# A change to a kernel

A Trainium2 kernel in raw Bass. Each change is traced through the code before it is run; then its result is given, and at the end why.

## The inputs

From the reference program:

~~~python
D_MODEL = 1024
BATCH = 1
SEQ = 512
DEPTH = 1
DEC_BATCH = 8
DEC_SEQ = 4
PAST_LEN = 2048
PAGE_SIZE = 128
D_MIX = D_MODEL
NSA_WIDTH = D_MIX // 2
GM_WIDTH = D_MIX - NSA_WIDTH
HEAD_DIM = 64
N_HEADS = NSA_WIDTH // HEAD_DIM
N_KV = 2
HPG = N_HEADS // N_KV
KV_WIDTH = N_KV * HEAD_DIM
L_BLK = 64
N_SEL = 16
WINDOW = 512
WIN_QBLK = 128
SEL_QBLK = 16
CMP_HIDDEN = 2 * HEAD_DIM
GM_DIM = 64
GM_GROUPS = GM_WIDTH // GM_DIM
CHUNK = 128
N_EGROUPS = 4
EXPERTS_PER_GROUP = 4
N_EXPERTS = N_EGROUPS * EXPERTS_PER_GROUP
TOP_K = 2
EXPERT_HIDDEN = 512
N_PROJ = NSA_WIDTH + 6 * KV_WIDTH + 3 * N_HEADS + 2 * GM_WIDTH
EPS = 1e-6
NEG_INF = -1e30
kernel_name = 'hymba_gmlp_nsa_hmoe_step'
~~~

The reference program's inputs, by name, type and shape:

~~~text
x_prompt: float32 [1, 512, 1024]
x_sample: float32 [8, 4, 1024]
cache_cmp_kv: float32 [1, 160, 128, 2, 2, 64]
cache_sel_kv: float32 [1, 160, 128, 2, 2, 64]
state_win_kv: float32 [1, 8, 512, 2, 2, 64]
page_table: int32 [8, 16]
norm1_g: float32 [1, 1024]
w_in: float32 [1, 1024, 2328]
pe_cmp: float32 [1, 2, 64, 64]
w_cmp1: float32 [1, 2, 4096, 128]
w_cmp2: float32 [1, 2, 128, 64]
gm_ln_g: float32 [1, 8, 64]
gm_ln_b: float32 [1, 8, 64]
w_spatial: float32 [1, 8, 128, 128]
b_spatial: float32 [1, 8, 128]
out_norm_g: float32 [1, 1024]
w_out: float32 [1, 1024, 1024]
norm2_g: float32 [1, 1024]
w_router_group: float32 [1, 1024, 4]
b_router_group: float32 [1, 4]
w_router_expert: float32 [1, 1024, 16]
b_router_expert: float32 [1, 16]
w_gate_e: float32 [1, 16, 1024, 512]
w_up_e: float32 [1, 16, 1024, 512]
w_down_e: float32 [1, 16, 512, 1024]
final_norm_g: float32 [1024]
~~~

## The kernel

This version passes the check below. Parts that the changes do not touch are left out, as marked.

~~~python
from contextlib import ExitStack
import numpy as np
import concourse.bass as bass
from concourse import mybir
F32 = mybir.dt.float32
I32 = mybir.dt.int32
U32 = mybir.dt.uint32
ALU = mybir.AluOpType
ACT = mybir.ActivationFunctionType
AX = mybir.AxisListType.X
P = 128
D = 1024
# ... lines 13 to 15 left out
NS = NB * NT
TOK = SEQ + NS
PT = SEQ // P
TILES = PT + 1
ROWS = [P] * PT + [NS]
# ... lines 21 to 28 left out
W = 512
GM = 8
# ... lines 31 to 119 left out
    earlier = (i[None, :] < i[:, None]).astype(np.float32).reshape(1, -1)
    return c, alibi, np.repeat(earlier, P, 0)
def hybrid_layer(nc, t, o):
    scratch_h2 = nc.dram_tensor("h2_rows", (TOK, D), F32, kind="Internal").ap()
    scratch_x3 = nc.dram_tensor("x3_rows", (TOK + CAP, D), F32, kind="Internal").ap()
    with ExitStack() as ctx:
# ... lines 126 to 128 left out
        def sem(name):
            if name not in sems:
                sems[name] = ctx.enter_context(nc.semaphore(name))
            return sems[name]
# ... lines 133 to 147 left out
        vcp = sb("vcp", [P, W])
# ... lines 149 to 168 left out
        pb = [ctx.enter_context(nc.psum_tensor(f"pb{i}", [P, 512], F32)) for i in range(8)]
# ... lines 170 to 173 left out
        ug = ugr[:, :].rearrange("p (i n) -> p i n", i=TILES)
        vn = vnr[:, :].rearrange("p (i n) -> p i n", i=TILES)
        ov = vn
# ... lines 177 to 188 left out
        wst = tabs[:, 1024:2048].rearrange("p (g n) -> p g n", g=GM)
        lsq = tabs[:, 2048:2560]
        wss = tabs[0:NS, 2560:2816].rearrange("p (g n) -> p g n", g=GM)
        bst = tabs[:, 2816:2824]
# ... lines 193 to 280 left out
        LAST = len(groups) - 1
        AFTER_SCORES = {5: [("turned", 0, 0)], 6: [("turned", 0, 2)], 19: [("turned", 1, 0)], 20: [("turned", 1, 2)]}
        AFTER_ALL = {0: [("selected", 0, 0)], 1: [("selected", 0, 1)], 2: [("selected", 0, 2)], 3: [("selected", 0, 3)],
                     5: [("turned", 0, 1)], 6: [("turned", 0, 3)], 7: [("values", 0, 0)],
                     8: [("small", 1, 0), ("window", 1, 0)], 10: [("importance", 1, 0)], 11: [("window_turned", 1, 0)],
# ... lines 286 to 294 left out
        def _(sp):
            def load(dst, src, name):
                sp.dma_start(dst, src).then_inc(sem(name), 16)
# ... lines 298 to 322 left out
            load(bst, t["bs_t"], "gm_in")
# ... lines 324 to 353 left out
            def x_rows(i, name):
                load(x2[0:ROWS[i], i, :], t["x"][i * P:i * P + ROWS[i], :], name)
# ... lines 356 to 415 left out
            for i in range(TILES):
                load(x2[0:ROWS[i], i, :], scratch_x3[i * P:i * P + ROWS[i], :], "x3_in%d" % i)
            for i in range(TILES):
                sp.wait_ge(sem("out_ready"), i + 1)
                dst = o[0][i * P:(i + 1) * P, :] if i < PT else o[1]
                sp.dma_start(dst, x2[0:ROWS[i], i, :]).then_inc(sem("stored"), 16)
            sp.wait_ge(sem("stored"), 16 * TILES)
        @block.tensor
        def _(te):
            def mm(out, lhsT, rhs, start=True, stop=True):
                return nc.tensor.matmul(out, lhsT, rhs, start=start, stop=stop)
# ... lines 427 to 491 left out
            def turned(n):
                nb, i = divmod(n, TILES)
                rows = ROWS[i]
# ... lines 495 to 499 left out
                for m in range(turn[nb]):
                    if nb == BLK_Q:
                        src = stg[0:rows, n % 2, 128 * m:128 * m + 128]
                    elif nb == BLK_KC:
                        src = stk[0:rows, i % 4, 128 * m:128 * m + 128] if m < 2 else kvn[0:rows, i, 0:128]
                    else:
                        src = kvn[0:rows, i, 256:384]
                    ins = nc.tensor.transpose(bank[:, 128 * m:128 * m + rows], src, ident[0:rows, 0:rows])
# ... lines 508 to 533 left out
            def window_turned(hf):
                te.wait_ge(sem("pw_ready"), hf + 1)
                te.wait_ge(sem("ptc_out"), hf + 1)
                for m in range(4):
                    nc.tensor.transpose(pb[STREAM][:, 128 * m:128 * m + 128], pwin[:, 128 * m:128 * m + 128], ident)
                te.wait_ge(sem("imp_out"), hf + 1)
                nc.tensor.transpose(pb[SMALL][0:32, 0:128], pwin[:, WIN:WINW], ident).then_inc(sem("win_turned"), 1)
# ... lines 541 to 580 left out
                    ins = mm(out[r, 256:384], ptcs[:, r], kvn[0:32, PT, 128:256], False, True)
                ins.then_inc(sem("samp_pv"), 1)
            def sampled(piece, hf, m):
                if piece == "small":
                    small_scores(hf)
                elif piece == "window":
                    window_scores(hf)
                elif piece == "importance":
                    importance(hf)
                elif piece == "window_turned":
                    window_turned(hf)
                elif piece == "selected":
                    selected_scores(hf, m)
                elif piece == "turned":
                    selected_turned(hf, m)
                else:
                    sampled_values(hf)
            def compressed_scores(c):
                if c == 0:
                    te.wait_ge(sem("pcomp_ready"), 2)
                else:
                    te.wait_ge(sem("pct_out"), 1)
                for k in range(2):
                    at = (2 * c + k) * P
                    out = pb[7][:, 64 * k:64 * k + 64].rearrange("p (g h n) -> p h g n", g=G, h=HPG)
                    for h in range(HPG):
                        ins = mm(out[:, h], qT[:, h, at:at + P], kcp[:, :])
                ins.then_inc(sem("pcs_mm"), 1)
            def compressed_turned(c):
                te.wait_ge(sem("pcp_ready"), c + 1)
# ... lines 611 to 617 stand in the diff
                ins.then_inc(sem("pcv_mm"), 1)
            def scores(s):
                i, b, hs = groups[s]
                n = P * (i + 1)
                if s == 0:
                    te.wait_ge(sem("gm_done"), 1)
                else:
                    te.wait_ge(sem("biased"), units_before[s])
                kt = (ksT, kwT)[b]
                for h in hs:
                    for g in range(G):
                        at = (h - hs[0]) * n
                        ins = mm(pb[g][:, at:at + n], qT[rows_of(g), h, i * P:i * P + P], kt[rows_of(g), 0:n])
                ins.then_inc(sem("score_mm"), 1)
            def turn_probs(s):
# ... lines 633 to 639 stand in the diff
                    for k in range(len(hs)):
                        for m in range(i + 1):
                            at = P * (m * len(hs) + k)
                            ins = nc.tensor.transpose(pb[4 + g][:, at:at + P],
                                                      prob[s % 3][:, g, n * k + P * m:n * k + P * m + P], ident)
                    ins.then_inc(sem("pt_mm"), 1)
            def values(s):
                i, b, hs = groups[s]
                for g in range(G):
                    te.wait_ge(sem("pt_out%d" % g), s + 1)
                pair = 2 * i + b
                if hs[0] == 0:
                    te.wait_ge(sem("pcv_ready"), 4)
                    if pair >= 1:
                        te.wait_ge(sem("oT_ready"), pair)
                n = P * len(hs)
                for m in range(i + 1):
                    for g in range(G):
                        col = 128 + 256 * b + 64 * g
                        ins = mm(pb[6][rows_of(g), P * hs[0]:P * hs[0] + n], kvn[:, m, col:col + 64],
                                 pts[s % 2][:, g, n * m:n * m + n], m == 0, m == i)
                ins.then_inc(sem("pv_mm"), 1)
            def turn_results(pair):
                te.wait_ge(sem("oT_ready"), pair + 1)
                if pair >= 1:
                    te.wait_ge(sem("combined"), pair)
                for h in range(HPG):
                    ins = nc.tensor.transpose(pb[7][:, P * h:P * h + P], oT[:, P * h:P * h + P], ident)
                ins.then_inc(sem("o_turned"), 1)
            project(0)
# ... lines 670 to 691 left out
            compress(1)
            for n in range(2 * TILES, 3 * TILES):
                project(n)
                if n > 2 * TILES:
                    turned(n - 1)
            turned(3 * TILES - 1)
            compress(2)
            for n in range(3 * TILES, 4 * TILES):
                project(n)
            compress(3)
            project(4 * TILES)
            compress_last()
            te.wait_ge(sem("turn_out"), 3 * TILES)
            te.wait_ge(sem("hrep_ready"), 1)
            for g in range(G):
                mm(pb[4][64 * g:64 * g + 64, 0:PBLK], w2[:, 0, :], hp[:, 0, PBLK * g:PBLK * (g + 1)])
            for half in range(2):
                ins = mm(pb[4][64 * half:64 * half + 64, 64:128], hrep, w2[:, 1, :])
            ins.then_inc(sem("comp_mm"), 1)
            project(4 * TILES + 1)
            small_scores(0)
            compressed_scores(0)
            window_scores(0)
            project(4 * TILES + 2)
            compressed_turned(0)
            importance(0)
            project(4 * TILES + 3)
            compressed_scores(1)
            project(4 * TILES + 4)
            te.wait_ge(sem("proj_out"), 5 * TILES)
# ... lines 722 to 732 stand in the diff
                rows = ROWS[i]
                te.wait_ge(sem("mix_ready"), r + 1)
                if r == 0:
                    te.wait_ge(sem("biased"), units_before[LAST + 1])
                else:
                    te.wait_ge(sem("mixT_ready"), 8 * r)
                for k in range(KD):
                    src = (ov, ug)[k // 4][0:rows, i, P * (k % 4):P * (k % 4) + P]
                    ins = nc.tensor.transpose(pb[k // 4][:, P * (k % 4):P * (k % 4) + rows], src,
                                              ident[0:rows, 0:rows])
                ins.then_inc(sem("mix_used"), 1)
            wo = ring[:, 4:6, :].rearrange("p s n -> p (s n)").rearrange("p (k n) -> p k n", k=KD)
            def out_product(r, n):
                i = ORDER[r]
                if n == 0:
                    te.wait_ge(sem("mixT_ready"), 8 * (r + 1))
                    for half in range(2):
                        te.wait_ge(sem("ring_in%d" % (4 + half)), WOUT_LOADS[half])
                    after(te, "x2_ready", 2 * r if r and ORDER[r - 1] == PT else 2 * r - 1)
                else:
                    after(te, "x2_ready", 2 * r)
                if i == PT:
                    for k in range(KD):
                        for q in range(4):
                            ins = mm(pb[4][NS * q:NS * q + NS, 0:256], mixT[r % 2][:, k, 0:NS],
                                     wo[:, k, 256 * q:256 * q + 256], k == 0, k == KD - 1)
                            if k == KD - 1 and q % 2:
                                ins.then_inc(sem("out_mm"), 1)
                    return
                for k in range(KD):
                    ins = mm(pb[4 + n][:, :], mixT[r % 2][:, k, :], wo[:, k, W * n:W * n + W], k == 0, k == KD - 1)
                ins.then_inc(sem("out_mm"), 1)
            def rows_in_columns(r, h):
                i = ORDER[r]
                rows = ROWS[i]
# ... lines 768 to 776 left out
            def router(r):
                rows = ROWS[ORDER[r]]
# ... lines 779 to 781 left out
                    te.wait_ge(sem("router_ready"), 1)
                else:
                    te.wait_ge(sem("logit_out"), r)
                for k in range(KD):
                    ins = mm(pb[7][0:rows, 0:24], h2T[:, k, 0:rows], wrg[:, k, :], k == 0, k == KD - 1)
                ins.then_inc(sem("logit_mm"), 1)
            oh = rt[:, 188:268].rearrange("p (i e) -> p i e", e=E)
            run = rt[:, 268:284]
            def positions(r):
                te.wait_ge(sem("onehot_ready"), r + 1)
                after(te, "in_slot", r)
                if r:
                    mm(pb[6][:, E * r:E * r + E], ones, run, True, False)
                ins = mm(pb[6][:, E * r:E * r + E], cst[:, C_TRI:C_TRI + P], oh[:, r, :], r == 0, True)
                if r == PT:
                    mm(pb[6][:, 96:96 + E], ones, run, True, False)
                    ins = mm(pb[6][:, 96:96 + E], ones, oh[:, r, :], False, True)
                ins.then_inc(sem("pos_mm"), 1)
            def tokens_in_slots(r, first=0):
                te.wait_ge(sem("in_slot"), first + r + 1)
                rows = ROWS[ORDER[r]]
                for k in range(2):
                    ins = mm(pb[1][0:CAP, 0:E], in_slot[0:rows, r, k, 0:CAP],
                             slot_of[0:rows, r, k, 0, :], r == 0 and k == 0, r == PT and k == 1)
                if r == PT:
                    ins.then_inc(sem("slot_mm"), 1)
            def weights_in_slots():
                for r in range(TILES):
                    rows = ROWS[ORDER[r]]
                    for k in range(2):
                        ins = mm(pb[7][0:CAP, 128:128 + E], in_slot[0:rows, r, k, 0:CAP],
# ... lines 813 to 819 stand in the diff
                if 0 <= v - 2 <= LAST:
                    turn_probs(v - 2)
                if v == LAST + 1:
                    mix_turn(0)
                if 0 <= v - 3 <= LAST:
                    values(v - 3)
                if v == 0:
                    compressed_values(1)
                if v >= 4 and pair_ended(v - 4) is not None:
                    turn_results(pair_ended(v - 4))
                for piece in AFTER_ALL.get(v, ()):
                    sampled(*piece)
            out_product(0, 0)
            turn_results(7)
            te.wait_ge(sem("samp_o"), 2)
            for hh in range(H):
                for hf in range(2):
                    at = C_SO + (hf * H + hh) * NS
                    ins = mm(pb[3][0:NS, 64 * hh:64 * hh + 64], cst[:, at:at + NS], osm[:, hf, :], hf == 0, hf == 1)
            ins.then_inc(sem("osamp_mm"), 1)
            mix_turn(1)
            out_product(0, 1)
            mix_turn(2)
            out_product(1, 0)
            rows_in_columns(0, 0)
            rows_in_columns(0, 1)
            out_product(1, 1)
            router(0)
            mix_turn(3)
            out_product(2, 0)
            rows_in_columns(1, 0)
# ... lines 851 to 934 left out
        def _(act):
            A = nc.scalar.activation
            for k in range(KD):
                if k % (KD // 2) == 0:
                    act.wait_ge(sem("x_in%d" % (k > 0)), 16)
                A(sq[k], xT[:, k, :], ACT.Square).then_inc(sem("sq_ready"), 1)
            act.wait_ge(sem("recip"), 1)
            A(rtok, rtok, ACT.Sqrt).then_inc(sem("rstd"), 1)
            def compress(s):
                for c in range(2):
                    act.wait_ge(sem("cmp_mm"), 2 * s + c + 1)
                    bank = pb[6 + c]
                    if c == 0:
                        A(hc[:, c, P * s:P * s + P], bank[:, 0:128], ACT.Gelu_apprx_tanh,
                          bias=peb[:, c:c + 1]).then_inc(sem("hc_ready"), 1)
                        continue
                    for b in range(2):
                        at = P * s + 64 * b
                        ins = A(hc[:, c, at:at + 64].rearrange("p (g j n) -> p j g n", g=G, n=2),
# ... lines 954 to 956 left out
            def samples_projected(nb, n, bank):
# ... lines 958 to 962 left out
                for j in range(4):
                    r = slice(NS * j, NS * j + NS)
                    if nb >= BLK_V:
                        ins = A((vn, ug)[nb - BLK_V][0:NS, PT, P * j:P * j + P], bank[r, 0:P], ACT.Gelu_apprx_tanh,
                                scale=rtok[r, PT:TILES])
                    elif nb == BLK_Q:
                        g, h = j // 2, 2 * (j % 2)
                        ins = A(stg[0:NS, n % 2, :].rearrange("p (h g d) -> p g h d", h=HPG, g=G)[:, g, h:h + 2],
                                bank[r, 0:P].rearrange("p (h d) -> p h d", h=2), ACT.Copy, scale=rsq[r, PT:TILES])
                    elif nb == BLK_KC:
                        dst = stk[0:NS, 0, P * j:P * j + P] if j < 2 else kvn[0:NS, PT, P * (j - 2):P * (j - 1)]
                        ins = A(dst, bank[r, 0:P], ACT.Copy, scale=rtok[r, PT:TILES])
                    else:
                        keys = min(70 * j + 70, 256) - 70 * j
                        ins = A(kvn[0:NS, PT, 256 + 70 * j:256 + 70 * j + keys], bank[r, 0:keys], ACT.Copy,
                                scale=rtok[r, PT:TILES])
                        if j == 3:
                            ins = A(gates[0:NS, PT, :], bank[r, keys:70], ACT.Copy, scale=rtok[r, PT:TILES])
                ins.then_inc(sem("proj_out"), 1)
            def projected(n):
                nb, i = divmod(n, TILES)
                rows = ROWS[i]
# ... lines 985 to 988 left out
                elif nb >= BLK_V:
                    A((vn, ug)[nb - BLK_V][0:rows, i, :], bank[0:rows, :], ACT.Gelu_apprx_tanh, scale=rtok[0:rows, i:i + 1]).then_inc(sem("proj_out"), 1)
                elif nb == BLK_Q:
                    if i >= 2:
                        act.wait_ge(sem("turned"), i - 1)
                    for g in range(G):
                        ins = A(stg[0:rows, n % 2, :].rearrange("p (h g d) -> p g h d", h=HPG, g=G)[:, g],
# ... lines 996 to 998 left out
                elif nb == BLK_KC:
                    if i == 0:
                        act.wait_ge(sem("turned"), TILES)
                    A(stk[0:rows, i % 4, :], bank[0:rows, 0:256], ACT.Copy, scale=rtok[0:rows, i:i + 1])
                    A(kvn[0:rows, i, 0:256], bank[0:rows, 256:512], ACT.Copy, scale=rtok[0:rows, i:i + 1]).then_inc(sem("proj_out"), 1)
                else:
                    A(kvn[0:rows, i, 256:512], bank[0:rows, 0:256], ACT.Copy, scale=rtok[0:rows, i:i + 1])
                    A(gates[0:rows, i, :], bank[0:rows, 256:280], ACT.Copy, scale=rtok[0:rows, i:i + 1]).then_inc(sem("proj_out"), 1)
# ... lines 1007 to 1009 left out
            def compressed_weights(hf):
                act.wait_ge(sem("cmp_biased"), hf + 1)
                A(small[:, 96:128], small[:, 96:128], ACT.Exp, scale=-1.0, bias=small[:, 128:129],
                  accum_out=small[:, 131:132]).then_inc(sem("pc_exp"), 1)
            def window_weights(hf):
                act.wait_ge(sem("win_biased"), hf + 1)
                A(pwin, pwin, ACT.Exp, scale=-1.0, bias=small[:, 130:131],
                  accum_out=small[:, 133:134]).then_inc(sem("pw_ready"), 1)
            def window_turned(hf):
                act.wait_ge(sem("win_turned"), hf + 1)
                nc.scalar.copy(pwin[:, 0:WIN], pb[STREAM][:, :])
                nc.scalar.copy(ptcw, pb[SMALL][0:32, 0:128]).then_inc(sem("ptw_out"), 1)
            def selected_weights(hf):
                act.wait_ge(sem("sel_low"), hf + 1)
                A(psel, psel, ACT.Exp, scale=-1.0, bias=small[:, 129:130],
# ... lines 1025 to 1031 left out
            def sampled(piece, hf, m):
# ... lines 1033 to 1038 left out
                elif piece == "window_turned":
                    window_turned(hf)
# ... lines 1041 to 1044 left out
            def compressed_exp(c):
                act.wait_ge(sem("pcx_ready"), c + 1)
                A(xc, xc, ACT.Exp, scale=-1.0).then_inc(sem("pce_ready"), 1)
            def compressed_out(c):
                act.wait_ge(sem("pcv_mm"), c + 1)
                for k in range(2):
                    nc.scalar.copy(ov[:, 2 * c + k, :], pb[7 - k][:, :]).then_inc(sem("pcv_ready"), 1)
            def exponentials(s):
# ... lines 1053 to 1058 left out
                for h in hs:
                    for g in range(G):
# ... lines 1061 to 1063 left out
                        A(v, v, ACT.Exp, scale=-1.0, bias=rt[:, 160 + u % 32:161 + u % 32],
# ... lines 1065 to 1083 left out
            act.wait_ge(sem("peb_ready"), 1)
            compress(0)
            for n in range(TILES + 2, 2 * TILES):
                projected(n)
            compress(1)
            act.wait_ge(sem("gates_zero"), 1)
            for n in range(2 * TILES, 3 * TILES):
                projected(n)
            act.wait_ge(sem("proj_out"), 3 * TILES)
            A(gates[:, :, :], gates[:, :, :], ACT.Exp, scale=-1.0).then_inc(sem("gate_exp"), 1)
            compress(2)
            for n in range(3 * TILES, 4 * TILES):
                projected(n)
            act.wait_ge(sem("recip"), 2)
            A(lst, lst, ACT.Sqrt).then_inc(sem("rstd"), 1)
            compress(3)
            for c in range(2):
                A(hp[:, c, :].rearrange("p (g i b) -> p i g b", g=G, i=PT),
                  pb[6 + c][:, 128:144].rearrange("p (i g b) -> p i g b", g=G, i=PT), ACT.Gelu_apprx_tanh,
                  bias=peb[:, c:c + 1]).then_inc(sem("pcmp_h"), 1)
            projected(4 * TILES)
            act.wait_ge(sem("comp_mm"), 1)
            for n in range(2):
                ins = nc.scalar.copy(kvn[32 + 32 * n:64 + 32 * n, PT, :], pb[7][32 * n:32 * n + 32, :])
            ins.then_inc(sem("comp_ready"), 1)
            projected(4 * TILES + 1)
            compressed_weights(0)
            compressed_exp(0)
            window_weights(0)
            projected(4 * TILES + 2)
            importance(0)
# ... lines 1115 to 1128 stand in the diff
            def mix_root(part, count):
                act.wait_ge(sem("recip"), count)
                A(part, part, ACT.Sqrt).then_inc(sem("rstd"), 1)
            def mixed(r):
                rows = ROWS[ORDER[r]]
                act.wait_ge(sem("mix_used"), r + 1)
                if r >= 2:
                    act.wait_ge(sem("out_mm"), 2 * (r - 1))
                for k in range(KD):
                    A(mixT[r % 2][:, k, 0:rows], pb[k // 4][:, P * (k % 4):P * (k % 4) + rows],
                      ACT.Copy, scale=vec[:, KD + k:KD + k + 1]).then_inc(sem("mixT_ready"), 1)
            def square_of(r, n):
                i = ORDER[r]
                act.wait_ge(sem("x2_ready"), 2 * r + n + 1)
                after(act, "x2_sq", 2 * r + n)
                A(work[0:ROWS[i], 2560:3072], x2[0:ROWS[i], i, W * n:W * n + W], ACT.Square,
                  accum_out=small[0:ROWS[i], 16 + 2 * i + n:17 + 2 * i + n]).then_inc(sem("x2_sq"), 1)
            def root_of(r):
                i = ORDER[r]
                act.wait_ge(sem("recip"), 5 + r)
                A(small[:, 48 + i:49 + i], small[:, 48 + i:49 + i], ACT.Sqrt).then_inc(sem("rstd"), 1)
            def columns_out(r):
                rows = ROWS[ORDER[r]]
                act.wait_ge(sem("x2_turned"), 2 * r + 1)
                after(act, "logit_mm", r)
                nc.scalar.copy(h2T[:, 0:4, 0:rows],
                               pb[2][:, :].rearrange("p (k n) -> p k n", k=4)[:, :, 0:rows]).then_inc(sem("x2T_ready"), 1)
            for v in range(LAST + 4):
                if v == 1:
                    compressed_out(1)
                for piece in AFTER_SCORES.get(v, ()):
                    sampled(*piece)
                if v <= LAST:
# ... lines 1162 to 1167 stand in the diff
                        mix_square(i, vcp[:, :])
                if v == LAST - 1:
                    mix_root(norms[:, :, 0:3], 3)
                if v == LAST + 1:
                    mixed(0)
                if v >= 3 and pair_ended(v - 3) is not None:
                    results_out(pair_ended(v - 3), v - 3)
                for piece in AFTER_ALL.get(v, ()):
                    sampled(*piece)
            act.wait_ge(sem("osamp_mm"), 1)
            nc.scalar.copy(ov[0:NS, PT, :], pb[3][0:NS, :]).then_inc(sem("osamp_out"), 1)
            act.wait_ge(sem("osamp_out"), 1)
            mix_square(PT, work[0:NS, 2560:3072])
            mixed(1)
            act.wait_ge(sem("combined"), 8)
            mix_square(3, work[:, 2560:3072])
            mix_root(norms[:, :, 3:5], 4)
            act.wait_ge(sem("mix_sq"), 2 * TILES)
            square_of(0, 0)
            square_of(0, 1)
            root_of(0)
            act.wait_ge(sem("attn_done"), 1)
            for r in range(1, PT):
                mixed(r + 1)
                columns_out(r - 1)
                square_of(r, 0)
                square_of(r, 1)
                root_of(r)
            columns_out(3)
            square_of(4, 0)
# ... lines 1198 to 1201 left out
            A(rt[:, 284:304], rt[:, 284:304], ACT.Exp).then_inc(sem("rt_exp"), 1)
            A(rt[:, 304:309], rt[:, 304:309], ACT.Exp).then_inc(sem("rt_exp"), 1)
# ... lines 1204 to 1209 left out
            def silu(n):
# ... lines 1211 to 1213 left out
                A(sg[par][:, :, 0:CAP], pb[2][:, 0:FE * CAP].rearrange("p (f n) -> p f n", f=FE), ACT.Silu).then_inc(sem("silu"), 1)
            def y_out(n):
                act.wait_ge(sem("y_mm"), 2 * n + 1)
                after(act, "y_added", 16 * adds_to(n - 1))
                A((y_last if n == E - 1 else ye[n % 2])[0:CAP, 0:512], pb[4 + 2 * (n % 2)][0:CAP, :], ACT.Copy, scale=slot_w[0:CAP, n:n + 1]).then_inc(sem("y_out0"), 1)
# ... lines 1219 to 1236 left out
            for i in range(TILES + 1):
                if i < TILES:
                    for n in range(2):
                        act.wait_ge(sem("x3_summed"), SUMMED[i][n])
                        A(ring[0:ROWS[i], 2 + i // 4, D * (i % 4) + W * n:D * (i % 4) + W * n + W],
                          x2[0:ROWS[i], i, W * n:W * n + W], ACT.Square,
                          accum_out=small[0:ROWS[i], 2 * i + n:2 * i + n + 1]).then_inc(sem("x3_sq"), 1)
                if i >= 1:
                    act.wait_ge(sem("recip"), 4 + TILES + i)
                    A(small[:, 31 + i:32 + i], small[:, 31 + i:32 + i], ACT.Sqrt).then_inc(sem("rstd"), 1)
        @block.vector
        def _(dve):
# ... lines 1249 to 1262 left out
            for k in range(1, KD):
                link(V.tensor_tensor(sq[0], sq[0], sq[k], ALU.add))
            dve.sem_inc(sem("ss_ready"), 1)
            dve.wait_ge(sem("rs_mm"), 1)
            link(V.tensor_scalar(rtok, pb[6][:, 0:TILES], 1.0 / D, EPS, ALU.mult, ALU.add))
# ... lines 1268 to 1271 left out
            def position_bias():
                dve.wait_ge(sem("pe_in"), 64)
                dve.wait_ge(sem("w1_in"), 16)
                for l in range(32):
                    for c in range(2):
                        if l == 0:
                            ins = V.tensor_scalar(pacc[:, c, :], w1[:, c, l, :], pe[:, c, l:l + 1], None, ALU.mult)
                        else:
                            ins = V.scalar_tensor_tensor(out=pacc[:, c, :], in0=w1[:, c, l, :], scalar=pe[:, c, l:l + 1],
                                                         in1=pacc[:, c, :], op0=ALU.mult, op1=ALU.add)
                    link(ins)
                dve.sem_inc(sem("pacc_ready"), 1)
            def turned(t):
                nb, i = divmod(t + BLK_Q * TILES, TILES)
                rows = ROWS[i]
# ... lines 1287 to 1292 left out
                elif nb == BLK_KC:
                    if i < PT:
                        for c in range(2):
                            src = bank[:, 128 * c:128 * c + 128].rearrange("p (b l q) -> p q l b", b=2, q=2)
                            for g in range(G):
                                for q in range(2):
                                    V.tensor_copy(xp[64 * q:64 * q + 64, c, i, :, 2 * g:2 * g + 2],
                                                  src[64 * g:64 * g + 64, q, :, :])
# ... lines 1301 to 1318 left out
                turned(t)
            dve.wait_ge(sem("gate_exp"), 1)
            gall = gates[:, :, :].rearrange("p i n -> p (i n)")
            link(V.tensor_scalar(gall, gall, 1.0, None, ALU.add))
            link(V.reciprocal(gall, gall))
            dve.sem_inc(sem("gate_ready"), 1)
            dve.wait_ge(sem("gm_in"), 96)
            V.tensor_tensor(wst, wst, cst[:, C_TRI:C_TRI + P][:, None, :].to_broadcast([P, GM, P]), ALU.mult
                            ).then_inc(sem("gm_ready"), 1)
            V.tensor_tensor(wss, wss, cst[0:NS, C_WS:C_WS + NS][:, None, :].to_broadcast([NS, GM, NS]), ALU.mult
                            ).then_inc(sem("gm_ready"), 1)
            link(V.memset(lst, 1.0))
            for i in range(TILES):
                rows = ROWS[i]
                dve.wait_ge(sem("proj_out"), BLK_V * TILES + i + 1)
                v = vn[0:rows, i, :].rearrange("p (g d) -> p g d", g=GM)
                mean, var = small[0:rows, 136:144], lst[0:rows, 8 * i:8 * i + 8]
                link(V.tensor_reduce(mean, v, AX, ALU.add))
                link(V.tensor_scalar(mean, mean, 1.0 / HD, None, ALU.mult))
                link(V.tensor_tensor(v, v, mean[:, :, None].to_broadcast([rows, GM, HD]), ALU.subtract))
                s2 = lsq[0:rows, :].rearrange("p (g d) -> p g d", g=GM)
                link(V.tensor_tensor(s2, v, v, ALU.mult))
                link(V.tensor_reduce(var, s2, AX, ALU.add))
            link(V.tensor_scalar(lst, lst, 1.0 / HD, EPS, ALU.mult, ALU.add))
            V.reciprocal(lst, lst).then_inc(sem("recip"), 1)
            dve.wait_ge(sem("rstd"), 2)
            for i in range(TILES):
                rows = ROWS[i]
                v = vn[0:rows, i, :].rearrange("p (g d) -> p g d", g=GM)
                r = lst[0:rows, 8 * i:8 * i + 8]
                link(V.tensor_tensor(v, v, r[:, :, None].to_broadcast([rows, GM, HD]), ALU.mult))
# ... lines 1350 to 1361 stand in the diff
                link(ins)
                dve.wait_ge(sem("gmv_out"), 16)
                dve.sem_inc(sem("gm_done"), 1)
            mc, ms, mw = (small[:, 128 + k:129 + k] for k in range(3))
            lc, ls, lw = (small[:, 131 + k:132 + k] for k in range(3))
            m2 = small[:, 134:135]
            gr = small[:, 136:139]
            lows = small[:, 140:145]
            pc = small[:, 96:128]
            cur = small[:, 0:32]
            imp = small[:, 56:88]
            def ttr(out, a, b, acc, scale=1.0):
                return V.tensor_tensor_reduce(out, a, b, scale, 3.0e38, ALU.add, ALU.min, acc)
            def small_scores(hf):
                if hf == 0:
                    dve.wait_ge(sem("kvc_first"), 16)
                    dve.wait_ge(sem("kvc_out"), 16 * (TILES - 1))
                link(V.memset(cur, BIG))
                link(V.tensor_copy(cur[:, 16 * hf:16 * hf + 16], cst[:, C_CU:C_CU + 16]))
                dve.wait_ge(sem("samp_small"), hf + 1)
                out = pb[SMALL]
                ttr(pc, out[:, 0:32], cst[:, C_SB:C_SB + BLKS], mc).then_inc(sem("cmp_biased"), 1)
                link(ttr(pwin[:, WIN:WINW], out[:, 32:64], cur, m2))
                link(ttr(psel[:, PAST:SELW], out[:, 64:96], cur, lows[:, 4:5]))
                t24 = small[:, 32:56]
                link(V.tensor_tensor(t24, out[:, 96:120], cst[:, C_HM:C_HM + 24], ALU.mult))
                link(V.tensor_reduce(gr, t24.rearrange("p (b h) -> p b h", b=3), AX, ALU.add))
                dve.wait_ge(sem("pc_exp"), hf + 1)
                link(V.reciprocal(lc, lc))
                V.tensor_scalar(pc, pc, lc, None, ALU.mult).then_inc(sem("pc_norm"), 1)
            def window_scores(hf):
# ... lines 1393 to 1395 left out
            def importance(hf):
# ... lines 1397 to 1405 left out
                link(V.tensor_tensor(penalty, penalty, cst[:, C_BL:C_BL + BLKS], ALU.add))
                link(V.tensor_tensor(psel[:, 0:PAST].rearrange("p (b l) -> p b l", b=BLKS),
                                     penalty[:, :, None].to_broadcast([P, BLKS, L]),
                                     cst[:, C_OF:C_OF + L][:, None, :].to_broadcast([P, BLKS, L]), ALU.add))
# ... lines 1410 to 1416 left out
            def sampled_values(hf):
# ... lines 1418 to 1423 left out
                for m in (1, 2):
                    link(V.scalar_tensor_tensor(out=sacc, in0=out[:, 128 + 128 * m:256 + 128 * m], scalar=gr[:, m:m + 1],
                                                in1=sacc, op0=ALU.mult, op1=ALU.add))
                link(V.tensor_scalar(osm[:, hf, :], sacc[:, 0:64], cst[:, C_GM:C_GM + 1], None, ALU.mult))
                V.scalar_tensor_tensor(out=osm[:, hf, :], in0=sacc[:, 64:128], scalar=cst[:, C_GM + 1:C_GM + 2],
                                       in1=osm[:, hf, :], op0=ALU.mult, op1=ALU.add).then_inc(sem("samp_o"), 1)
# ... lines 1430 to 1465 left out
            def compressed_biased(c):
# ... lines 1467 to 1470 left out
                link(V.tensor_tensor(xc, xc, cst[:, C_PB + 128 * c:C_PB + 128 * c + 128], ALU.add))
# ... lines 1472 to 1474 left out
            def compressed_probs(c):
                dve.wait_ge(sem("pce_ready"), c + 1)
                link(V.tensor_reduce(sm, x3, AX, ALU.add))
# ... lines 1478 to 1483 left out
            def compressed_out(c):
                dve.wait_ge(sem("pct_mm"), c + 1)
                V.tensor_copy(pcT[c], pb[7][:, 128:256]).then_inc(sem("pct_out"), 1)
            def combine(pair):
# ... lines 1488 to 1495 left out
                dve.wait_ge(sem("o_turned"), pair + 1)
                scaled = oT
                link(V.tensor_tensor(scaled.rearrange("p (g h d) -> p g h d", g=G, h=HPG),
                                     pb[7][:, :].rearrange("p (h g d) -> p g h d", g=G, h=HPG),
                                     ri.rearrange("p (g h) -> p g h", g=G)[:, :, :, None].to_broadcast([P, G, HPG, HD]),
                                     ALU.mult))
                V.tensor_tensor(ov[:, i, :], ov[:, i, :], scaled, ALU.add).then_inc(sem("combined"), 1)
                dve.wait_ge(sem("combined"), pair + 1)
            dve.wait_ge(sem("pcmp_h"), 2)
            V.tensor_copy(hrep.rearrange("p (g h n) -> p g h n", g=G, h=HPG),
                          hp[:, 1, :].rearrange("p (g n) -> p g n", g=G)[:, :, None, :].to_broadcast([P, G, HPG, PBLK])
                          ).then_inc(sem("hrep_ready"), 1)
            dve.wait_ge(sem("comp_mm"), 1)
            V.tensor_copy(kcs[:, :], pb[6][:, 0:256]).then_inc(sem("comp_ready"), 1)
            dve.wait_ge(sem("comp_mm"), 2)
            link(V.memset(kcp[:, :], 0.0))
            for g in range(G):
                ins = V.tensor_copy(kcp[rows_of(g), PBLK * g:PBLK * g + PBLK], pb[4][rows_of(g), 0:PBLK])
            ins.then_inc(sem("pcomp_ready"), 1)
            link(V.tensor_copy(small[:, 96:160], pb[4][:, 64:128]))
            V.tensor_tensor(vcp[:, :].rearrange("p (h d) -> p h d", h=H),
                            small[:, 96:160][:, None, :].to_broadcast([P, H, HD]),
                            cst[:, C_VM:C_VM + H][:, :, None].to_broadcast([P, H, HD]), ALU.mult
                            ).then_inc(sem("pcomp_ready"), 1)
            dve.wait_ge(sem("pcomp_ready"), 2)
            small_scores(0)
            compressed_biased(0)
            window_scores(0)
            compressed_probs(0)
            compressed_out(0)
# ... lines 1526 to 1533 stand in the diff
            def mix_scaled(i):
                rows = ROWS[i]
                for m in range(2):
                    v = (ov, ug)[m][0:rows, i, :]
                    ins = V.tensor_scalar(v, v, norms[0:rows, 1 - m, i:i + 1], None, ALU.mult)
                    if m == 0:
                        link(ins)
                ins.then_inc(sem("mix_ready"), 1)
            for v in range(LAST + 6):
                if v <= LAST:
                    bias(v)
                if 0 <= v - 2 <= LAST:
                    probs_out(v - 2)
                if v >= 5 and pair_ended(v - 5) is not None:
                    combine(pair_ended(v - 5))
                if v == LAST - 1:
                    dve.wait_ge(sem("mix_sq"), TILES + 3)
                    mix_mean(norms[:, :, 0:3])
                if v == LAST:
                    dve.wait_ge(sem("rstd"), 3)
                    for i in range(3):
                        mix_scaled(i)
                for piece in AFTER_ALL.get(v, ()):
                    sampled(*piece)
            link(V.memset(small[:, 0:64], 1.0))
            dve.sem_inc(sem("attn_done"), 1)
            dve.wait_ge(sem("mix_sq"), 2 * TILES)
            mix_mean(norms[:, :, 3:5])
            dve.wait_ge(sem("rstd"), 4)
            mix_scaled(PT)
# ... lines 1564 to 1579 left out
            def routing_prepared():
# ... lines 1581 to 1595 left out
                link(V.tensor_scalar(token, token, 1.0, None, ALU.add))
                link(V.tensor_scalar(empty_row, token[:, 0:1], float(TOK), None, ALU.add))
            def residual(r, n):
                i = ORDER[r]
                dve.wait_ge(sem("out_mm"), 2 * r + n + 1)
                if i == PT:
                    for q in (2 * n, 2 * n + 1):
                        v = x2[0:NS, PT, 256 * q:256 * q + 256]
                        ins = V.tensor_tensor(v, pb[4][NS * q:NS * q + NS, 0:256], v, ALU.add)
                else:
                    v = x2[:, i, W * n:W * n + W]
                    ins = V.tensor_tensor(v, pb[4 + n][:, :], v, ALU.add)
                ins.then_inc(sem("x2_ready"), 1)
            def norm_of(r):
# ... lines 1610 to 1612 left out
                link(V.tensor_tensor(rs, small[:, 16 + 2 * i:17 + 2 * i], small[:, 17 + 2 * i:18 + 2 * i], ALU.add))
                link(V.tensor_scalar(rs, rs, 1.0 / D, EPS, ALU.mult, ALU.add))
                V.reciprocal(rs, rs).then_inc(sem("recip"), 1)
                dve.wait_ge(sem("rstd"), 5 + r)
            def normed(r):
                i = ORDER[r]
                rows = ROWS[i]
# ... lines 1620 to 1623 left out
            def columns_out(r):
                rows = ROWS[ORDER[r]]
# ... lines 1626 to 1629 left out
            def chosen_of(r):
                i = ORDER[r]
                rows = ROWS[i]
                lg = logits[:, 24 * r:24 * r + 24]
                dve.wait_ge(sem("logit_mm"), r + 1)
                V.scalar_tensor_tensor(out=lg[0:rows, :], in0=pb[7][0:rows, 0:24], scalar=small[0:rows, 48 + i:49 + i],
                                       in1=brg[0:rows, :], op0=ALU.mult, op1=ALU.add).then_inc(sem("logit_out"), 1)
# ... lines 1637 to 1640 left out
                link(V.tensor_tensor(le.rearrange("p (g e) -> p g e", g=4), lg[:, 8:24].rearrange("p (g e) -> p g e", g=4),
                                     mask4[:, :, None].to_broadcast([P, 4, 4]), ALU.add))
# ... lines 1643 to 1657 left out
            def placed(r):
# ... lines 1659 to 1663 left out
                elif r < PT:
                    link(V.tensor_tensor(run, run, oh[:, r, :], ALU.add))
                link(V.tensor_reduce(pos[:, r, :], prod, AX, ALU.add))
                slots_of(r)
            def slots_of(r):
                rows = ROWS[ORDER[r]]
# ... lines 1670 to 1709 left out
            def token_table(b):
# ... lines 1711 to 1715 left out
                V.scalar_tensor_tensor(out=slot_tokens[0:CAP, E * b:E * b + E], in0=nowhere, scalar=-1.0, in1=found,
                                       op0=ALU.add, op1=ALU.add).then_inc(sem("slots_ready"), 1)
# ... lines 1718 to 1722 left out
            link(V.tensor_reduce(gsum, ge, AX, ALU.add))
            link(V.reciprocal(gsum, gsum))
            link(V.tensor_scalar(w1c, ex2, 1.0, None, ALU.add))
# ... lines 1726 to 1776 left out
            with dve.If(more != 0):
                for b in range(1, PASSES):
                    V.tensor_scalar(rt[:, 440:450], rt[:, 440:450], -float(CAP), None, ALU.add).then_inc(sem("nowhere"), 1)
# ... lines 1780 to 1787 left out
            def summed(i, n):
# ... lines 1789 to 1793 left out
                if i == PT:
                    for q in (2 * n, 2 * n + 1):
                        v = x2[0:NS, PT, 256 * q:256 * q + 256]
                        ins = V.tensor_tensor(v, bank[NS * (q % 2):NS * (q % 2) + NS, 0:256], v, ALU.add)
                else:
                    v = x2[:, i, W * n:W * n + W]
                    ins = V.tensor_tensor(v, bank[:, :], v, ALU.add)
                ins.then_inc(sem("x3_summed"), 1)
            def mean_square(i):
                dve.wait_ge(sem("x3_sq"), 2 * i + 2)
                rs = small[:, 32 + i:33 + i]
                link(V.tensor_tensor(rs, small[:, 2 * i:2 * i + 1], small[:, 2 * i + 1:2 * i + 2], ALU.add))
                link(V.tensor_scalar(rs, rs, 1.0 / D, EPS, ALU.mult, ALU.add))
                V.reciprocal(rs, rs).then_inc(sem("recip"), 1)
            def last_norm(i):
                rows = ROWS[i]
# ... lines 1810 to 1835 left out
        def _(po):
            def store(dst, src, name, n=16):
                po.dma_start(dst, src).then_inc(sem(name), 16)
# ... lines 1839 to 1851 left out
            for i in range(TILES):
                po.wait_ge(sem("proj_out"), BLK_KC * TILES + i + 1)
                dst = o[2][i * P:i * P + P] if i < PT else o[3]
                po.dma_start(dst, stk[0:ROWS[i], i % 4, :]).then_inc(sem("kvc_first" if i == 0 else "kvc_out"), 16)
            half_pages(2)
            for i in range(TILES):
                rows = ROWS[i]
# ... lines 1859 to 1867 left out
            po.dma_start(o[8], vn[0:NS, PT, :]).then_inc(sem("gmv_out"), 16)
# ... lines 1869 to 1878 left out
            def rows_stored(r):
                i = ORDER[r]
                rows = ROWS[i]
# ... lines 1882 to 1902 left out
            def added(n):
# ... lines 1904 to 1906 left out
                po.indirect_dma_start(scratch_x3, bass.IndirectOffsetOnAxis(slot_tokens[0:CAP, n:n + 1].bitcast(U32), 0),
                                      ye[n % 2][0:CAP, :], None, compute_op=ALU.add).then_inc(sem("y_added"), 16)
# ... lines 1909 to 1934 left out
def _layouts(inp):
# ... lines 1936 to 1938 left out
    consts, alibi, earlier = constants()
# ... lines 1940 to 1944 left out
    return {
# ... lines 1946 to 1957 left out
        "ws_t": ws.transpose(2, 0, 1).reshape(P, GM * P),
        "ws_s": np.tile(ws[:, :NT, :NT].transpose(2, 0, 1), (NB, 1, NB)).reshape(NS, GM * NS),
# ... lines 1960 to 1970 left out
_SHAPES = [(1, SEQ, D), (NB, NT, D)] + [(1, 1, SEQ, 2, G, HD), (1, NB, NT, 2, G, HD)] * 3 + [(1, NB, NT, GM, HD)]
# ... lines 1972 to 1986 left out
~~~

## The check

Each version is built for the chip and then run in the instruction-level simulator with its race detector on. The run must end, and the outputs must be finite and agree with the reference within bounds. A version can fail by a data race, a semaphore race, a deadlock, NaN or inf, wrong values, a read of memory that it has not written, or a refusal by the build. The simulator fills memory that was never written with NaN and refuses most reads of bytes that still belong to an earlier tile.

## Change 1, to the kernel above

~~~diff
--- before.py
+++ after.py
@@ -611,7 +611,7 @@
                 nc.tensor.transpose(pb[7][:, 128:256], xc, ident).then_inc(sem("pct_mm"), 1)
             def compressed_values(c):
                 te.wait_ge(sem("pct_out"), 2)
-                te.wait_ge(sem("gm_done"), 1)
+                te.wait_ge(sem("gm_done"), 3)
                 after(te, "pcv_ready", 2 * c)
                 for k in range(2):
                     ins = mm(pb[7 - k][:, :], pcT[c][rows_of(k), :], vcp[rows_of(k), :])
@@ -633,7 +633,9 @@
                 i, b, hs = groups[s]
                 n = P * (i + 1)
                 te.wait_ge(sem("probs"), units_before[s + 1])
-                if s >= 1:
+                if s == 0:
+                    te.wait_ge(sem("gm_done"), 2)
+                else:
                     te.wait_ge(sem("pt_out0"), s)
                     te.wait_ge(sem("pt_out1"), s)
                 for g in range(G):
@@ -722,11 +724,14 @@
             te.wait_ge(sem("gm_ready"), 3)
             te.wait_ge(sem("comp_ready"), 2)
             for g in range(GM):
-                mm(pb[(0, 1, 4, 5)[g // 2]][:, 256 * (g % 2):256 * (g % 2) + 256], wst[:, g, :], vn[:, 0:PT, 64 * g:64 * g + 64])
+                mm(pb[(0, 1, 4, 5)[g // 2]][:, 256 * (g % 2):256 * (g % 2) + 256], wst[:, g, :], vn[:, 0:PT, 64 * g:64 * g + 64]
+                   ).then_inc(sem("gm_mm"), 1)
+            for g in range(GM):
                 ins = mm(pb[6][0:NS, 64 * g:64 * g + 64], wss[:, g, :], vn[0:NS, PT, 64 * g:64 * g + 64])
             ins.then_inc(sem("gm_mm"), 1)
             compressed_turned(1)
             window_turned(0)
+            scores(0)
             compressed_values(0)
             def mix_turn(r):
                 i = ORDER[r]
@@ -813,7 +818,7 @@
                                  slot_of[0:rows, r, k, 1, :], r == 0 and k == 0, r == PT and k == 1)
                 ins.then_inc(sem("slot_mm"), 1)
             for v in range(LAST + 4):
-                if v <= LAST:
+                if 0 < v <= LAST:
                     scores(v)
                 for piece in AFTER_SCORES.get(v, ()):
                     sampled(*piece)
@@ -1115,14 +1120,13 @@
             projected(4 * TILES + 3)
             projected(4 * TILES + 4)
             compressed_exp(1)
-            act.wait_ge(sem("gm_done"), 1)
-            for i in range(TILES):
+            window_turned(0)
+            act.wait_ge(sem("gm_done"), 3)
+            compressed_out(0)
+            def gated_square(i):
                 after(act, "mix_sq", i)
-                A(ov[0:ROWS[i], i, :], ug[0:ROWS[i], i, :], ACT.Square,
+                A(vcp[0:ROWS[i], :], ug[0:ROWS[i], i, :], ACT.Square,
                   accum_out=rt[0:ROWS[i], 362 + i:363 + i]).then_inc(sem("mix_sq"), 1)
-            window_turned(0)
-            act.wait_ge(sem("mix_sq"), TILES)
-            compressed_out(0)
             def mix_square(i, junk):
                 act.wait_ge(sem("mix_sq"), TILES + ORDER.index(i))
                 A(junk, ov[0:ROWS[i], i, :], ACT.Square, accum_out=rt[0:ROWS[i], 367 + i:368 + i]).then_inc(sem("mix_sq"), 1)
@@ -1162,6 +1166,8 @@
                     exponentials(v)
                 if 0 <= v - 2 <= LAST:
                     probs_out(v - 2)
+                if 2 <= v < 2 + TILES:
+                    gated_square(v - 2)
                 if v == LAST - 2:
                     act.wait_ge(sem("combined"), 6)
                     for i in range(3):
@@ -1350,12 +1356,16 @@
                 link(V.tensor_tensor(vn[0:rows, i, :], vn[0:rows, i, :], lng[0:rows, :], ALU.mult))
                 link(V.tensor_tensor(vn[0:rows, i, :], vn[0:rows, i, :], lnb[0:rows, :], ALU.add))
             dve.sem_inc(sem("gm_ready"), 1)
-            def gating():
-                dve.wait_ge(sem("gm_mm"), 1)
-                for g in range(GM):
+            def gating(groups_now):
+                for g in groups_now:
+                    dve.wait_ge(sem("gm_mm"), 2 * (g // 2) + 2)
                     u = ug[:, 0:PT, 64 * g:64 * g + 64]
                     src = pb[(0, 1, 4, 5)[g // 2]][:, 256 * (g % 2):256 * (g % 2) + 256].rearrange("p (c d) -> p c d", c=PT)
-                    V.scalar_tensor_tensor(out=u, in0=src, scalar=bst[:, g:g + 1], in1=u, op0=ALU.add, op1=ALU.mult)
+                    ins = V.scalar_tensor_tensor(out=u, in0=src, scalar=bst[:, g:g + 1], in1=u, op0=ALU.add, op1=ALU.mult)
+                ins.then_inc(sem("gm_done"), 1)
+            def gating_samples():
+                dve.wait_ge(sem("gm_mm"), GM + 1)
+                for g in range(GM):
                     u = ug[0:NS, PT, 64 * g:64 * g + 64]
                     ins = V.scalar_tensor_tensor(out=u, in0=pb[6][0:NS, 64 * g:64 * g + 64], scalar=bss[:, g:g + 1], in1=u,
                                                  op0=ALU.add, op1=ALU.mult)
@@ -1526,8 +1536,10 @@
             importance(0)
             compressed_biased(1)
             compressed_probs(1)
-            gating()
+            gating(range(0, 4))
+            gating(range(4, GM))
             compressed_out(1)
+            gating_samples()
             def mix_mean(part):
                 link(V.tensor_scalar(part, part, 1.0 / W, EPS, ALU.mult, ALU.add))
                 V.reciprocal(part, part).then_inc(sem("recip"), 1)
~~~

### Trace

1. The hunks, in order.
   - `compressed_values`: the `gm_done` wait goes from 1 to 3 (writes pb[7], pb[6]).
   - `turn_probs(0)`: a new wait for `gm_done` 2 (writes pb[4], pb[5]).
   - Gating matmuls: the loop is split. The eight token matmuls (banks 0, 1, 4, 5) each increment `gm_mm`; then come eight sample matmuls into pb[6] with one increment. `scores(0)` moves ahead of `compressed_values(0)`.
   - Tensor loop: `0 < v <= LAST` for scores.
   - ACT: `window_turned(0)` is first, then the `gm_done` 3 wait, then `compressed_out(0)`. The five squares become `gated_square(i)`, with junk in `vcp` instead of `ov`.
   - ACT loop: `gated_square(v - 2)` for v = 2 to 6.
   - DVE: `gating` takes groups and increments `gm_done`; `gating_samples` follows `compressed_out(1)`.

2. Counts of `gm_mm`. Token matmul g brings it to g+1, and the last sample matmul brings it to 9. DVE waits `2 * (g // 2) + 2`: g=0 and 1 wait 2, g=2 and 3 wait 4, g=4 wait 6, g=7 wait 8. Bank `(0, 1, 4, 5)[g // 2]` holds groups 2(g//2) and 2(g//2)+1, so at the wait both writes to that bank are complete. Is a bank read while TensorE writes it? Bank 0 is read at count 2 while TensorE is in bank 1 or later, and bank 5 only at 8. `gating_samples` waits `GM + 1` = 9, the end of the writes to pb[6]. The Trainium skill (PSUM) makes a collision a matter of same bank and same quadrant, and none is found here. Matmuls complete in program order by the tensor engine page, so each count names a definite set.

3. Start flags. Each gating matmul is a group of its own with `start=True`. The second one in a bank clears bits and not data, and nothing accumulates onto the first half. Both halves survive.

4. Counts of `gm_done`. `gating(range(0, 4))` gives 1 on its g=3 instruction, `gating(range(4, GM))` gives 2 on g=7, and `gating_samples` gives 3 through `link(ins)`, the `gmv_out` wait and `dve.sem_inc`. Does an increment on the fourth instruction cover the reads of the first three? The PSUM page calls the VectorE queue strict FIFO, and each instruction streams before the next; they write disjoint columns of `ug`. The third increment comes from the sequencer, but only after `link` on the last instruction, so it cannot overtake the second.

5. Bank reuse.
   - `scores(0)` waits `gm_done` 1 and writes pb[0] and pb[1], whose readers are g=0..3. Covered.
   - `turn_probs(0)` waits 2 and writes pb[4] and pb[5], whose readers are g=4..7. Covered.
   - `compressed_values(0)` waits 3 and `pct_out` 2 and writes pb[7] and pb[6]. pb[6] was read by `gating_samples`, and pb[7][:, 128:256] by the DVE `compressed_out(1)`. Covered.
   - The numbers of STREAM and SMALL are left out. Their TensorE order against gating and scores changes only by `scores(0)`, which comes after `window_turned(0)` as before.

6. Is there a cycle? TensorE runs the gating matmuls, `compressed_turned(1)` (needs `pcp_ready` 2), `window_turned(0)`, `scores(0)`, `compressed_values(0)`. DVE runs `compressed_probs(1)`, both gatings, `compressed_out(1)` (needs `pct_mm` 2), `gating_samples`, then `bias(0)`.
   - `pcp_ready` 2 comes from DVE before gating.
   - `pct_mm` 2 comes from TensorE before any `gm_done` wait.
   - `gm_done` 1 and 3 need only `gm_mm`, `pct_mm` and `gmv_out`.
   - `window_turned(0)` on TensorE waits `pw_ready` 1, `ptc_out` 1 and `imp_out` 1. ACT issues `window_weights(0)` and `importance(0)` before this point, and DVE's `importance(0)` is before gating.
   - ACT `window_turned(0)` then waits `win_turned` 1, which TensorE reaches without any later ACT work.
   No cycle.

7. Loop start. TensorE v=0: no scores, and `compressed_values(1)` needs `pcv_ready` 2, from ACT's `compressed_out(0)` before its loop. That needs `pcv_mm` 1, from `compressed_values(0)`. ACT v=0 runs `exponentials(0)`; v=1 runs `compressed_out(1)`, which waits `pcv_mm` 2. TensorE v=1 runs `scores(1)` with `biased` at `units_before[1]`, from DVE `bias(0)`, which needs `score_mm` 1, already issued. TensorE v=3 runs `values(0)`, whose `pcv_ready` 4 comes from ACT v=1. All can be met. `scores(0)` is issued exactly once.

8. Junk in `vcp`. Its reader is `vcp[rows_of(k), :]` in `compressed_values(0)` and `(1)`. Can `gated_square(0)` overwrite it while c=1 still reads? It is at v=2, after ACT at v=1 has waited `pcv_mm` 2, which is incremented on the last matmul of c=1. That closes the WAR. The DVE write of `vcp` precedes `pcomp_ready` 2, on which `compressed_scores(0)` waits, so it is ordered too. The shape is [P, 512] against `ug` rows of 512, in SBUF, legal for ACT.

9. Squares against each other. `gated_square(i)` waits `mix_sq` i, so v=2 runs with no earlier square, v=4 (i=2) waits 2, and v=6 (i=4) waits 4. Afterwards `mix_sq` is 5. The first `mix_square(i, vcp[:, :])`, at v = LAST-2, waits `TILES + ORDER.index(i)`, at least 5. AFTER_SCORES names v=20 for half 1, so the loop runs well past 6. DVE's `TILES + 3` and the final `2 * TILES` keep their totals.

10. Inputs of the squares. `ug` is final at `gm_done` 3, which ACT has waited. The next writer of `ug` is `mix_scaled` on DVE, after `mix_sq` 8 and `rstd` 3, beyond all five squares. The accumulators `rt[:, 362 + i]` must already live until LAST-1 in the older order, so a later write meets no new tenant in the printed lines; the initialisation of the norms is in lines left out.

11. `ov`, which is `vn`. The removed squares wrote `ov` as junk, and `act.wait_ge(sem("mix_sq"), TILES)` guarded that; both go together. `compressed_out(0)` now writes `ov[:, 0:2]` after `gm_done` 3, which implies `gm_mm` 9, so all matmul reads of `vn` are complete, and `gmv_out` 16, so the store of `vn[0:NS, PT, :]` has landed. Does anything read `ov` before a write? `combine` adds onto `ov[:, i, :]`, and TensorE's `values` waits `pcv_ready` 4 first, so all four tiles are written. The samples' row gets `nc.scalar.copy(ov[0:NS, PT, :], ...)` before its square.

12. ACT `window_turned(0)` is earlier. It writes `pwin[:, 0:WIN]` after `win_turned` 1, once both TensorE reads are done; `ptcw` gets its first half-0 value. Later consumers wait on `ptw_out` or stand in lines left out; an earlier increment cannot release them before the copy. Printed waits on `gm_mm` and `gm_done` all carry new counts or a count that fits; an unseen waiter is not guessed at.

13. Weighing. No printed access loses its order, no semaphore total disagrees, and the arithmetic is unchanged. The riskiest new access is the ACT junk write into `vcp` while TensorE might still read it for c=1; `act.wait_ge(sem("pcv_mm"), c + 1)` at v=1 closes it. Next is `scores(0)` overwriting banks 0 and 1, closed by `gm_done` 1. The forecast is a pass.

Verdict before the run: it passes the check (chance of passing: 88 in 100).

### Result

The version passed the check. It also gave the right result on a Trainium2 chip.

## Why change 1 passed

A near version failed with a data race:

~~~text
PsumBankConflict: PSUM bank conflict (core 0): DVE READ(pb0) and the earlier PE WRITE(pb0) both use PSUM bank 0, partitions 0-31, and nothing orders them: the earlier instruction is PE instruction #694 and engine DVE is only synchronized with PE instructions through #693.
Prior Instruction I-3062 :  PE Matmult out=[dt.float32@pb0_set+256:[[512, 128], [1, 256]]] in=[dt.float32@vnr_set+64:[[2560, 128], [512, 4], [1, 64]], dt.float32@tabs_set+1152:[[4096, 128], [1, 128]]] start_tensor_calc=True stop_tensor_calc=True tile_size=(128, 128) tile_position=(0, 0)  update:S[gm_mm]++1
[cut]
~~~

From that version to this one:

~~~diff
--- before.py
+++ after.py
@@ -1359,5 +1359,5 @@
             def gating(groups_now):
                 for g in groups_now:
-                    dve.wait_ge(sem("gm_mm"), g + 1)
+                    dve.wait_ge(sem("gm_mm"), 2 * (g // 2) + 2)
                     u = ug[:, 0:PT, 64 * g:64 * g + 64]
                     src = pb[(0, 1, 4, 5)[g // 2]][:, 256 * (g % 2):256 * (g % 2) + 256].rearrange("p (c d) -> p c d", c=PT)
~~~

The tightest place is the gating overlap: with too low a wait, DVE would read one half of a PSUM bank while TensorE could still be writing the other half. Token matmuls g=0 and g=1 both write pb[0], and each adds one to `gm_mm`. The line `dve.wait_ge(sem("gm_mm"), 2 * (g // 2) + 2)` makes DVE wait for 2 before g=0 and g=1, 4 for bank 1, 6 for bank 4 and 8 for bank 5, so both writes to a bank are over before its first read.

The near version waited `g + 1`. At g=0 it read pb[0] at count 1. The message names the pair: DVE READ(pb0) against PE #694, with DVE synchronized only through #693. Instruction I-3062 is matmul g=1: output offset 256, `vnr_set+64`, and `tabs_set+1152`, which is 1024 + 128. The bytes differ, but the bank and partitions 0-31 are shared. The skill's PSUM page says such a pair collides even at disjoint columns.

The parent kernel was protected by a single `gm_mm` increment after all the matmuls. Overwrites are held by `gm_done`: 1 before `scores(0)`, 2 before `turn_probs(0)` and 3 before `compressed_values(0)`. Junk in `vcp` waits behind `pcv_mm` 2, taken by ACT at v=1, with the first square at v=2. The version also gave the right result on the chip.

The trace in hindsight. The forecast was right. Step 2 decided it: it asked whether a bank is read while TensorE writes it, and recounted the waits 2, 4, 6 and 8 per bank, exactly the point where the near version raced. Steps 5 and 8 closed bank reuse and the `vcp` junk. Step 13 ranked the `vcp` write as riskiest, while the run shown tests the bank pairing. Step 6 took `pcp_ready` 2 from DVE lines left out, step 5 left STREAM and SMALL without numbers, and steps 10 and 12 left the initialisation of the norms and the later `ptw_out` consumers unseen; the pass settles these for the run made.

To carry over. When one completion count after a batch of matmuls is split so that VectorE can start early, check that each wait covers every matmul that writes the same PSUM bank and quadrant, not only the columns being read.
